# A change to a kernel

A Trainium2 kernel in Tile. Each change is traced through the code before it is run; then its result is given, and at the end why.

## The inputs

From the reference program:

~~~python
D_MODEL = 1024
BATCH = 1
SEQ = 1024
DEPTH = 1
GRID_W = 64
CTX_LEN = 256
N_MOD = 6
EPS = 1e-6
NEG_INF = -1e30
HEAD_DIM = 64
NA_WIDTH = D_MODEL // 2
NA_HEADS = NA_WIDTH // HEAD_DIM
LRU_WIDTH = D_MODEL // 4
LRU_HEADS = 4
LRU_BLOCK = LRU_WIDTH // LRU_HEADS
SC_WIDTH = D_MODEL - NA_WIDTH - LRU_WIDTH
COL_Q = 0
COL_K = COL_Q + NA_WIDTH
COL_V = COL_K + NA_WIDTH
COL_RX = COL_V + NA_WIDTH
COL_RG = COL_RX + LRU_WIDTH
COL_SB = COL_RG + LRU_WIDTH
COL_SC = COL_SB + SC_WIDTH
COL_SX = COL_SC + SC_WIDTH
IN_WIDTH = COL_SX + SC_WIDTH
LRU_CONV = 4
LRU_CONV_LEFT = 2
RG_C = 8.0
SC_CONV = 3
SC_CONV_LEFT = 1
WIN_R = 8
WIN_C = 16
Q_COLS = 16
K_COLS = 32
N_EXPERTS = 16
N_GROUPS = 4
E_PER_GROUP = N_EXPERTS // N_GROUPS
TOP_K = 2
D_EXPERT = 512
kernel_name = 'hybrid_na_rglru_shortconv_moe_dit'
~~~

The reference program's inputs, by name, type and shape:

~~~text
x: float32 [1, 1024, 1024]
c: float32 [1, 1024]
ctx: float32 [1, 256, 1024]
c_ctx: float32 [1024]
w_ada: float32 [1, 1024, 6144]
b_ada: float32 [1, 6144]
norm_mix_g: float32 [1, 1024]
w_in: float32 [1, 1024, 2816]
lru_conv_w: float32 [1, 4, 256]
lru_conv_b: float32 [1, 256]
rg_w: float32 [1, 2, 2, 4, 64, 64]
rg_b: float32 [1, 2, 2, 256]
rg_lam: float32 [1, 2, 256]
na_rpb: float32 [1, 8, 15, 31]
sc_conv_w: float32 [1, 3, 256]
sc_conv_b: float32 [1, 256]
mix_out_g: float32 [1, 1024]
w_out: float32 [1, 1024, 1024]
norm_ffn_g: float32 [1, 1024]
w_router: float32 [1024, 16]
b_router: float32 [16]
w_gate: float32 [1, 16, 1024, 512]
w_up: float32 [1, 16, 1024, 512]
w_down: float32 [1, 16, 512, 1024]
final_g: float32 [1024]
~~~

## The kernel

This version passes the check below. Parts that the changes do not touch are left out, as marked.

~~~python
from contextlib import ExitStack
import numpy as np
import concourse.bass as bass
import concourse.tile as tile
from concourse import mybir
F32 = mybir.dt.float32
F32R = mybir.dt.float32r
I32 = mybir.dt.int32
U32 = mybir.dt.uint32
AF = mybir.ActivationFunctionType
ALU = mybir.AluOpType
AX = mybir.AxisListType
PSUM = bass.MemoryType.PSUM
DRAM = bass.MemoryType.DRAM
P = 128
D = 1024
KD = D // P
T = 1024
C = 256
TA = T + C
TL = T + 2 * P
NE = 16
# ... lines 23 to 35 left out
def rev(ap):
    dims = [list(d) for d in ap.ap]
# ... lines 38 to 46 left out
class Kernel:
    def __init__(self, tc, a, dbg=None):
        self.tc, self.nc, self.a, self.dbg = tc, tc.nc, a, dbg or {}
        self.V, self.S, self.G, self.E = self.nc.vector, self.nc.scalar, self.nc.gpsimd, self.nc.tensor
# ... lines 51 to 55 left out
    def load(self, out, in_, eng=None):
        return (eng or self.nc.sync).dma_start(out=out, in_=in_)
# ... lines 58 to 64 left out
    def rsqrt_mean(self, ms, n):
        self.V.tensor_scalar(ms, ms, 1.0 / n, EPS, op0=ALU.mult, op1=ALU.add)
        self.G.tensor_tensor(out=ms, in0=ms, in1=self.half[:, 0:1].to_broadcast(list(ms.shape)), op=ALU.pow)
    def run(self):
        tc, nc, a, V = self.tc, self.nc, self.a, self.V
        with ExitStack() as es:
            const = es.enter_context(self.pool("const", bufs=1))
            dram = es.enter_context(self.pool("dram", space=DRAM, bufs=1))
            vec = const.tile([P, P], F32, name="vec")
            V.memset(vec, 0.0)
            self.load(vec[0:V_N, :], a["vecs"])
            cst = self.cst = const.tile([P, C_N], F32, name="cst")
            self.load(cst, a["cst"])
            self.vec = vec
# ... lines 79 to 82 left out
            self.vt = const.tile([P, P], F32, name="vt")
# ... lines 84 to 86 left out
            self.over, self.done, self.order, self.cnts = (const.tile([1, n], I32, name=c) for c, n in (
                ("over", NE), ("done", NE), ("order", NE), ("cnts", 7)))
# ... lines 89 to 92 left out
            self.mod_d = dram.tile([4, D], F32, name="mod_d")
            self.acc_d = dram.tile([T + P, D], F32, name="acc_d")
            self.h2_d = dram.tile([T, D], F32, name="h2_d")
            self.list_d = dram.tile([NE * TL, 2], I32, name="list_d")
# ... lines 97 to 117 left out
    def start(self):
        a, V, S, G, E = self.a, self.V, self.S, self.G, self.E
        ident, vt, sil = self.ident, self.vt, self.sil
        self.win, self.ws, self.acc = {}, {}, {}
        with self.pool("xp", side="right") as xp:
# ... lines 123 to 142 left out
            E.transpose(pv[:, 0:P], self.vec, ident)
            V.tensor_copy(vt, pv[:, 0:P])
            sg = self.lc
            S.activation(sg, vt[:, 0:16], AF.Exp, scale=-1.0)
            V.tensor_scalar_add(sg, sg, 1.0)
            V.reciprocal(sg, sg)
            V.tensor_mul(sil, vt[:, 0:16], sg)
# ... lines 150 to 162 left out
            def weigh(j):
# ... lines 164 to 168 left out
                for w, k0 in ((1, KA + KG), (0, 0)):
                    V.tensor_scalar_mul(mc[w], wk(k0), sv(w, k0))
                    for k in range(k0 + 1, KV):
                        V.scalar_tensor_tensor(out=mc[w], in0=wk(k), scalar=sv(w, k), in1=mc[w], op0=ALU.mult, op1=ALU.add)
                for k in range(KA, KA + KG):
                    G.tensor_scalar_mul(mt[0][:, 0], wk(k), sv(1, k))
                    G.tensor_add(out=mc[1], in0=mc[1], in1=mt[0][:, 0])
                for k in range(KA):
                    G.tensor_add(out=mc[1], in0=mc[1], in1=mt[1][:, k])
# ... lines 178 to 187 left out
            def mods(j, pm):
                md = xp.tile([P, 2, 2], F32, name="md", bufs=2)
                V.tensor_tensor(out=md, in0=pm, in1=vt[:, V_BA + j:V_BA + 16:8, None].to_broadcast([P, 2, 2]), op=ALU.add)
                am = xp.tile([P, 2], F32, name="am", bufs=3)
                V.tensor_scalar(am, md[:, 1, :], 1.0, vt[:, V_GM + j:V_GM + j + 1], op0=ALU.add, op1=ALU.mult)
# ... lines 193 to 221 left out
            self.split_w(0, G)
# ... lines 223 to 227 left out
            self.split_w(1, G)
# ... lines 229 to 265 left out
    def steps(self, i, g, k0, k1):
# ... lines 267 to 271 left out
        for k in range(k0, k1):
            r = self.hc[k] if g == 2 else self.h[k][:, :, o:o + n]
            for q, (l, m) in enumerate(((whi, 0), (whi, 1), (wlo, 0))):
                self.E.matmul(ps[:, 0:n], l[:, k, :], r[:, m, :], start=(k == 0 and q == 0), stop=(k == KD - 1 and q == 2))
        return o, n, ps[:, 0:n]
    def lru_consts(self):
        a, V, S, G, vt, lc = self.a, self.V, self.S, self.G, self.vt, self.lc
        z, u, s, q = (lc[:, 4 * i:4 * i + 4] for i in range(4))
        V.tensor_scalar_mul(z, vt[:, V_LAM:V_LAM + 4], -1.0)
        V.scalar_tensor_tensor(out=u, in0=z, scalar=-1.0, in1=z, op0=ALU.mult, op1=ALU.min)
# ... lines 282 to 292 left out
        V.scalar_tensor_tensor(out=q, in0=q, scalar=2.0, in1=z, op0=ALU.mult, op1=ALU.add)
        V.tensor_scalar_mul(lc[:, 0:4], q, 4.0)
        V.tensor_scalar_mul(lc[:, 4:8], q, -4.0)
        V.tensor_scalar_mul(self.hb, vt[:, V_RB:V_RB + 8], 0.5)
        gw = self.gw = self.vp.tile([P, 8, P], F32, name="gw", bufs=1)
        G.memset(gw, 0.0)
# ... lines 299 to 301 left out
    def inproj(self, hc_es):
        a, V, S, G, E = self.a, self.V, self.S, self.G, self.E
        vt, lc, hb, ones, ident = self.vt, self.lc, self.hb, self.ones, self.ident
# ... lines 305 to 310 left out
        def pump(*queues):
            for tasks in queues:
                for t in list(tasks):
                    if next(t, 0) == 0:
# ... lines 315 to 318 left out
        def conv(ch, rx):
            xc = free.pop(0)
            xcs[ch] = xc
            V.tensor_scalar(xc[:, 0:LW], rx[:, 0:LW], vt[:, V_CW + ch:V_CW + ch + 1], vt[:, V_CB + ch:V_CB + ch + 1],
                            op0=ALU.mult, op1=ALU.add)
            for k in range(1, 4):
                w = vt[:, V_CW + 2 * k + ch:V_CW + 2 * k + ch + 1]
                V.scalar_tensor_tensor(out=xc[:, 0:LW], in0=rx[:, k:k + LW], scalar=w, in1=xc[:, 0:LW], op0=ALU.mult, op1=ALU.add)
            free.append(rx)
        def lru(ch, d):
# ... lines 329 to 331 left out
            bufs = [free.pop(0) for _ in range(4)]
# ... lines 333 to 343 left out
            V.scalar_tensor_tensor(out=ti, in0=ti, scalar=1.0, in1=xc[:, 0:n], op0=ALU.add, op1=ALU.mult)
            yield 1
            S.activation(tr, av, AF.Square)
            V.scalar_tensor_tensor(out=th, in0=tr, scalar=1.0, in1=th, op0=ALU.add, op1=ALU.mult)
# ... lines 348 to 351 left out
            V.tensor_tensor_scan(out=r(tr[:, 1026:1282]), data0=r(av[:, 1026:1282]), data1=r(ti[:, 1026:1282]), initial=0.0,
                                 op0=ALU.mult, op1=ALU.add)
            h0 = tr[:, 1026:1027] if d else tr[:, 1281:1282]
            V.tensor_tensor_scan(out=r(th[:, 0:T]), data0=r(av[:, 0:T]), data1=r(ti[:, 0:T]), initial=h0,
                                 op0=ALU.mult, op1=ALU.add)
            yield 1
            if d:
                y = ylru[ch]
                G.tensor_add(out=y[:, 0:T], in0=y[:, 0:T], in1=th[:, 0:T])
# ... lines 361 to 365 left out
        def lrus():
            for _ in range(1):
# ... lines 368 to 371 left out
        def gelu(ch, x):
# ... lines 373 to 377 left out
            V.tensor_scalar(w, w, 0.044715, 1.0, op0=ALU.mult, op1=ALU.add)
            G.tensor_mul(out=w, in0=w, in1=xv)
            yield 1
            S.activation(w, w, AF.Tanh, scale=GELU_C)
            V.scalar_tensor_tensor(out=w, in0=w, scalar=1.0, in1=xv, op0=ALU.add, op1=ALU.mult)
# ... lines 383 to 386 left out
        def norm(ys, base):
            while len(free) < 4 or (base == 0 and not all(gelu_done)):
                yield 1
            sq = [free.pop(0) for _ in ys]
            for ch in range(2):
                S.activation(sq[ch][:, 0:T], ys[ch][:, 0:T], AF.Square)
            G.tensor_add(out=sq[0][:, 0:T], in0=sq[0][:, 0:T], in1=sq[1][:, 0:T])
# ... lines 394 to 399 left out
            V.tensor_scalar(rc, pn, 1.0 / 256, EPS, op0=ALU.mult, op1=ALU.add)
            G.tensor_tensor(out=rc, in0=rc, in1=self.half[:, 0:1].to_broadcast([P, 8]), op=ALU.pow)
            yield 1
            hl = [[sq[ch], free.pop(0)] for ch in range(2)]
            for hh in range(2):
                pr = self.psu.tile([P, 512], F32, name="ps")
                for t in range(4):
                    E.matmul(pr[:, t * P:(t + 1) * P], rc[:, hh * 4 + t:hh * 4 + t + 1].to_broadcast([P, P]), ident,
                             start=True, stop=True)
                for ch in range(2):
                    y = ys[ch][:, hh * 512:hh * 512 + 512]
                    V.scalar_tensor_tensor(out=y, in0=y, scalar=vt[:, V_MG + base + ch:V_MG + base + ch + 1],
# ... lines 412 to 425 left out
        def mod_rows():
# ... lines 427 to 436 left out
            for p in range(4):
                acc = self.mo.tile([P, D], F32, name="macc")
                row = self.mo.tile([1, D], F32, name="mrow")
                self.load(row, a["b_row"][:, (p + 2) * D:(p + 3) * D])
                for k in range(KD):
# ... lines 442 to 445 left out
                    else:
                        V.scalar_tensor_tensor(out=acc, in0=wa, scalar=self.sil[:, k:k + 1], in1=acc, op0=ALU.mult, op1=ALU.add)
# ... lines 448 to 452 left out
                G.tensor_sub(out=lo, in0=acc, in1=hi.bitcast(F32))
                yield 1
                for hh in range(2):
                    cs = slice(hh * 512, hh * 512 + 512)
                    pr = self.psu.tile([P, 512], F32, name="ps")
                    for i, x in enumerate((hi, lo)):
                        E.matmul(pr[0:1, :], one, x[:, cs], start=(i == 0), stop=(i == 1))
                    V.tensor_add(row[:, cs], pr[0:1, :], row[:, cs])
                self.load(self.mod_d[p:p + 1, :], row)
                yield 1
        def bias_table():
            for ty, s in enumerate((15, 7, -1)):
# ... lines 465 to 488 left out
        rxs = [free.pop(0) for _ in range(2)]
# ... lines 490 to 509 left out
        for ch in range(2):
            pb, sx = free.pop(0), free.pop(0)
            p, y = pb, sx
            V.memset(p[:, 0:1], 0.0)
            V.memset(p[:, T + 1:T + 2], 0.0)
            b = 2 + 3 * ch
            block(b, lambda g, o, n, ps: S.copy(sx[:, o:o + n], ps))
            block(b + 1, lambda g, o, n, ps: V.tensor_mul(p[:, 1 + o:1 + o + n], ps, sx[:, o:o + n]))
            V.tensor_scalar(y[:, 0:T], p[:, 0:T], vt[:, V_SW + ch:V_SW + ch + 1], vt[:, V_SB + ch:V_SB + ch + 1],
                            op0=ALU.mult, op1=ALU.add)
            for k in range(1, 3):
                w = vt[:, V_SW + 2 * k + ch:V_SW + 2 * k + ch + 1]
                V.scalar_tensor_tensor(out=y[:, 0:T], in0=p[:, k:k + T], scalar=w, in1=y[:, 0:T], op0=ALU.mult, op1=ALU.add)
            block(b + 2, lambda g, o, n, ps: V.tensor_mul(y[:, o:o + n], ps, y[:, o:o + n]))
            ysc[ch] = y
            free.append(pb)
        gx = [free.pop(0) for _ in range(2)]
        side.append(norm(ysc, 2))
        for ch in range(2):
            x = gx[ch]
            block(8 + ch, lambda g, o, n, ps: S.copy(x[:, o:o + n], ps))
            side.append(gelu(ch, x))
        side.append(norm(ylru, 0))
        def ev_v(ch):
            pend = []
            def transposes():
                o, n, vT = pend.pop()
                pt = self.pst.tile([P, 512], F32, name="pt")
                for i in range(n // P):
                    E.transpose(pt[:, i * P:(i + 1) * P], vT[:, i * P:(i + 1) * P], ident)
                nb = n // P
                vo = vos[0][:, 0:T].bitcast(F32R).rearrange("p (b j d) -> p b j d", j=2, d=64)
                vos.append(vos.pop(0))
                pv = pt[:, 0:n].rearrange("p (b d) -> p b d", d=64)
                S.copy(vo[:, 0:2 * nb, 0, :], pv)
                V.tensor_sub(vo[:, 0:2 * nb, 1, :], pv, vo[:, 0:2 * nb, 0, :].bitcast(F32))
                self.load(self.v_d[o:o + n, 2 * ch:2 * ch + 2].rearrange("(b p) h j d -> p b (h j d)", p=P),
                          vo[:, 0:2 * nb].rearrange("p (b h) j d -> p b (h j d)", h=2).bitcast(F32))
            def ev(g, o, n, ps):
                if pend:
                    transposes()
                vT = self.vp.tile([P, 512], F32, name="vT", bufs=2)
                S.copy(vT[:, 0:n], ps)
                pend.append((o, n, vT))
            return ev, transposes
        flush = None
        vos = [free.pop(0) for _ in range(3)]
        for ch in range(4):
            ev, fl = ev_v(ch)
            def evac(g, o, n, ps):
                nonlocal flush
                if g == 0 and flush:
                    flush()
                    flush = None
                ev(g, o, n, ps)
            block(10 + ch, evac)
            flush = fl
        flush()
# ... lines 568 to 573 stand in the diff
        for ch in range(4):
            def ev(g, o, n, ps):
                for b in range(2):
                    h, r, q = 2 * ch + b, slice(64 * b, 64 * b + 64), slice(64 - 64 * b, 128 - 64 * b)
                    kx = self.kxc[h // 4][:, h % 4] if g == 2 else self.kx[h][:, o:o + n]
                    S.copy(kx[r], ps[r])
                    V.tensor_sub(kx[q], ps[r], kx[r].bitcast(F32))
            block(14 + ch, ev)
        drain(late)
        hc_es.close()
        qp = self.kq_es.enter_context(self.pool("qp", side="right", bufs=1))
        qs = [lambda dt, i=i: qp.tile([P, D], dt, name=f"q{i}") for i in range(16)]
        self.qs = [[qs[8 * j + i](F32R) for i in range(8)] for j in range(2)]
        self.kq = ks[:8] + qs[8:15] + qs[:8] + qs[15:] + ks[8:]
        self.ep = self.ep_es.enter_context(self.pool("ep", side="right", bufs=1))
        self.masks, self.bts = {}, []
        self.bias_tile(self.ep)
        self.mask(0)
        self.bias(0)
        for ch in range(4):
            def ev(g, o, n, ps):
                for b in range(2):
                    qh, ql = (x[2 * ch + b] for x in self.qs)
                    r = slice(64 * b, 64 * b + 64)
                    hv = tiled(qh[r], g)
                    S.copy(hv, grid(ps[r]))
                    V.tensor_sub(tiled(ql[r], g), grid(ps[r]), hv.bitcast(F32))
            block(18 + ch, ev)
            for b in range(2):
                r, q = slice(64 * b, 64 * b + 64), slice(64 - 64 * b, 128 - 64 * b)
                for x in self.qs:
                    x = x[2 * ch + b].bitcast(F32)
                    self.load(x[q], x[r])
    def bias_tile(self, pool):
        bt = pool.tile([P, 2, D], F32, name=f"bt{len(self.bts)}")
        self.G.memset(bt[:, :, 384:640], 0.0)
        self.bts.append(bt)
    def mask(self, n):
        self.masks[n] = self.ep.tile([P, 2, 384], F32, name="mask")
        for g in range(2):
            self.load(self.masks[n][:, g], self.a["mask"][3 * g + TY[n]])
    def bias(self, p):
        n, h, bt = p // 4, 2 * (p % 4), self.bts[p % 2]
        for g in range(2):
            o = (128, 0)[g]
            v = bass.AP(tensor=bt.tensor, offset=bt[:, g, 0:1].offset, ap=[list(bt.ap[0]), [640, 2], [1, 384]])
            self.load(v, self.b_d[h:h + 2, TY[n], :, o:o + 384].rearrange("h p k -> p h k"))
            self.G.tensor_add(out=v, in0=v, in1=self.masks[n][:, g:g + 1].to_broadcast([P, 2, 384]))
    def attention(self):
        a, V, S, G, E = self.a, self.V, self.S, self.G, self.E
        ident = self.ident
        ii = self.cst[:, C_II:C_II + 64]
        self.bp_es, self.ps_es = ExitStack(), ExitStack()
        bp = self.bp_es.enter_context(self.pool("bp", bufs=1))
        self.block = lambda i, dt: bp.tile([P, D], dt, name=f"block{i}")
        self.blocks = [None] * 8
        self.bias_tile(self.ep_es.enter_context(self.pool("ep2", side="right", bufs=1)))
# ... lines 631 to 633 left out
        with self.pool("ap") as ap:
            grow = ap.tile([P, 512], F32, name="grow", bufs=1)
            vc = ap.tile([P, 2, 8, P], F32R, name="vc", bufs=1)
            vws, ys, lss, pys, phs, sms, pts, pvs, yTs = ({} for _ in range(9))
# ... lines 638 to 645 left out
            def scores(u, g):
# ... lines 647 to 658 left out
                V.tensor_tensor_reduce(out=sm, in0=ps[:, all_], in1=self.bts[(u // 2) % 2][:, g, b0:b0 + 640], op0=ALU.add,
# ... lines 660 to 678 left out
            def values(u, part):
# ... lines 680 to 688 left out
                for q, (pp, m, w, b0, b1) in enumerate(jobs):
# ... lines 690 to 695 left out
                    else:
                        x = pp[:, 0, b0]
                        mv = bass.AP(tensor=x.tensor, offset=x.offset, ap=[list(x.ap[0]), [(5 + b1 - b0) * P, 2], [1, P]])
# ... lines 699 to 703 left out
            def back(u):
                n, h = divmod(u, 8)
                if h % 4 == 0:
                    pys[n] = psy.tile([P, 2, 4, 64], F32, name="py")
# ... lines 708 to 711 left out
                if h % 4 == 3:
# ... lines 713 to 715 left out
                    V.tensor_tensor(out=ys[n].rearrange("p g (h d) -> p g h d", d=64)[:, :, hs], in0=pys[n],
                                    in1=ls[:, :, hs, None].to_broadcast([P, 2, 4, 64]), op=ALU.mult)
            nms = {}
            def norm(n, g):
                y = ys[n][:, g]
                self.show("yna", y, 2 * n + g)
                ms = nms[n, g] = ap.tile([P, 1], F32, name="ms")
                S.activation(ap.tile([P, 640], F32, name="sm", bufs=3)[:, 0:512], y, AF.Square, accum_out=ms)
                self.rsqrt_mean(ms, 512)
            def norm2(n, g):
                y = ys[n][:, g]
                V.scalar_tensor_tensor(out=y, in0=y, scalar=nms.pop((n, g)), in1=grow, op0=ALU.mult, op1=ALU.mult)
            def norm3(n, g):
                y = ys[n][:, g]
                yn = self.block(4, F32R) if n == 3 and g else ap.tile([P, D], F32R, name="yn", bufs=1)
                yn = [yn[:, j * 512:j * 512 + 512].rearrange("p (b q) -> p b q", q=P) for j in range(2)]
                pt = pss.tile([P, 1024], F32, name="ps")
                for b in range(4):
                    E.transpose(pt[:, b * P:(b + 1) * P], y[:, b * P:(b + 1) * P], ident)
                yv = [t.rearrange("p b q -> p (b q)") for t in yn]
                self.split(yv[0], yv[1], pt[:, 0:512])
                c = (2 * n + g) * P
                for j in range(2):
                    self.load(self.y_d[j][0:512, c:c + P].rearrange("(b p) q -> p b q", p=P), yn[j].bitcast(F32))
            self.load(vc.bitcast(F32), self.v_d[T:TA].rearrange("(b p) h j d -> p b h (j d)", p=P))
            windows(0)
            self.load(grow, a["mg"][:, 0:512].to_broadcast([P, 512]))
            last = 32
            for g in range(2):
                expo(0, g, scores(0, g))
            for u in range(last + 2):
                n, h = divmod(u, 8)
                if h == 4 and n < 3:
                    self.mask(n + 1)
                    windows(n + 1)
                if h % 2 == 1 and (u + 3) // 2 < 16:
                    self.bias((u + 3) // 2)
                for g in range(2):
                    mx = scores(u + 1, g) if u + 1 < last else None
                    sub = turn(u, g) if u < last else None
                    if mx is not None and g == 0:
                        expo(u + 1, g, mx)
                    if 1 <= u <= last:
                        values(u - 1, g)
                        if g:
                            copy_y(u - 1)
                    if mx is not None and g:
                        expo(u + 1, g, mx)
                    if sub:
                        sub()
                    if g == 0 and u >= 2:
                        back(u - 2)
                    if n > 0:
                        step = {(2, 0): (norm, 0), (2, 1): (norm, 1), (3, 0): (norm2, 0), (3, 1): (norm3, 0),
                                (4, 0): (norm2, 1), (4, 1): (norm3, 1)}.get((h, g))
                        if step:
                            step[0](n - 1, step[1])
                self.wout_step(u)
            for g in range(2):
                norm(3, g)
# ... lines 776 to 792 stand in the diff
                self.load(self.blocks[k], a["w_out"][k * P:(k + 1) * P, :])
        if u >= 26:
            k = u - 26
            hi, lo, raw = self.kq[k](F32R), self.kq[15 + k](F32R), self.blocks[k % 4]
            if k % 2 or k == 6:
                self.split(hi, lo, raw)
            else:
                self.G.tensor_copy(hi, raw)
                self.G.tensor_sub(lo, raw, hi.bitcast(F32))
            if k < 4:
                self.load(raw, a["w_out"][(k + 4) * P:(k + 5) * P, :])
            self.whi.append(hi)
            self.wlo.append(lo)
        if u == 30:
            self.mix_load(0, [self.kq[i] for i in (8, 9, 10)])
        if u == 31:
            self.ep_es.close()
# ... lines 810 to 839 stand in the diff
            sl = slice(it * P, (it + 1) * P)
            if bufs is None:
                bufs = [lambda dt, c=c: self.op.tile([P, D], dt, name=c, bufs=1) for c in ("ys0", "ys1", "xt")] if it % 2 \
                    else self.kq[23:]
            ys, xt = [f(F32R) for f in bufs[:2]], bufs[2](F32)
            ys = [y.rearrange("p (k q) -> p k q", q=P) for y in ys]
            for j in range(2):
                self.load(ys[j].bitcast(F32), self.y_d[j][:, sl].rearrange("(k p) q -> p k q", p=P))
            self.load(xt, natural(self.a["x"], it))
            self.ins[it] = ys, xt
    def wout(self, it, halves=(0, 1), k0=0, k1=KD):
        ys = self.ins[it][0]
        for hh in halves:
            cs = slice(hh * 512, hh * 512 + 512)
            if k0 == 0:
                self.po[hh] = self.ps[0].tile([P, D], F32, name="ps")[:, 0:512]
            for k in range(k0, k1):
                for i, (y, w) in enumerate(((0, self.whi), (0, self.wlo), (1, self.whi))):
                    self.E.matmul(self.po[hh], ys[y][:, k, :], w[k][:, cs],
                                  start=(k == 0 and i == 0), stop=(k == KD - 1 and i == 2))
    def residual(self, it):
        V, G, xt, po, row = self.V, self.G, self.ins[it][1], self.po, self.rows[0]
        x1 = self.x1 = self.kq[11](F32) if it == 0 else self.block(9, F32) if it == 1 else self.op.tile([P, D], F32, name="x1")
        for hh in range(2):
            cs = slice(hh * 512, hh * 512 + 512)
            V.tensor_tensor(out=x1[:, cs], in0=po[hh], in1=row[:, cs], op=ALU.mult)
            yield
            V.tensor_add(out=x1[:, cs], in0=x1[:, cs], in1=xt[:, cs])
            if hh:
                self.show("x1", x1, slice(it * P, (it + 1) * P))
            yield
    def mixout(self):
        tc, nc, a, V, S, G, E = self.tc, self.nc, self.a, self.V, self.S, self.G, self.E
        cst, ident, ones, rows = self.cst, self.ident, self.ones, self.rows
        list_d = self.list_d
        pss, psv, psy = self.ps
        op = self.op = self.op_es.enter_context(self.pool("op2", side="right"))
        bp = self.bp_es.enter_context(self.pool("bp2", bufs=1))
        first8 = self.block
        self.block = lambda i, dt: bp.tile([P, D], dt, name=f"block{i}") if i > 7 else first8(i, dt)
        self.blocks[4:] = [self.block(i, F32) for i in range(4, 11)]
        self.raws = self.blocks[:9]
        self.los, self.his = [], []
        osum = op.tile([P, NE], F32, name="osum", bufs=4)
        V.memset(osum, 0.0)
        state = dict(osum=osum)
        scat = []
        first = Weights(self, 0)
        self.queue, self.ws = [first], [first]
        pc = psv.tile([P, NE], F32, name="pv")
        E.matmul(pc, ones, self.sws, start=True, stop=True)
        V.tensor_add(self.br, self.br, pc)
        x1s, xTs, h2s, mss, routed, hots = {0: self.x1}, {}, {}, {}, {}, {}
        def norm(it, residual=()):
            h2 = h2s[it] = op.tile([P, D], F32, name="h2")
            ms = op.tile([P, 2], F32, name="ms", bufs=3)
            for hh in range(2):
                cs = slice(hh * 512, hh * 512 + 512)
                if residual:
                    for _ in range(2):
                        next(residual)
# ... lines 901 to 909 left out
            for hh in range(2):
                cs = slice(hh * 512, hh * 512 + 512)
                V.scalar_tensor_tensor(out=h2[:, cs], in0=x1[:, cs], scalar=ms, in1=rows[2][:, cs], op0=ALU.mult, op1=ALU.mult)
                yield
                (V if it == 7 else G).tensor_add(out=h2[:, cs], in0=h2[:, cs], in1=rows[1][:, cs])
                yield
        def after(n, task):
            for _ in range(n):
                yield
            yield from task
        def together(*tasks):
            tasks = list(tasks)
            while tasks:
                for t in list(tasks):
                    if next(t, 0) == 0:
                        tasks.remove(t)
# ... lines 926 to 932 left out
        def logits(xT):
            pl = psv.tile([P, NE], F32, name="pv")
            for k in range(KD):
                E.matmul(pl, xT[:, k, :], self.wr[:, k, :], start=(k == 0), stop=(k == KD - 1))
            return pl
        def route(it, pl):
            q = op.tile([P, 12, NE], F32, name="q", bufs=3)
# ... lines 940 to 948 left out
            V.tensor_tensor_reduce(out=lg, in0=lg, in1=self.br, op0=ALU.add, op1=ALU.min, scale=-1.0, scalar=3.0e38, accum_out=c[:, 0:1])
# ... lines 950 to 957 left out
            for i, a0, a1 in ((0, pg[:, :, 0::2], pg[:, :, 1::2]), (2, pg[:, :, 0:2], pg[:, :, 2:4]), (4, pg[:, :, 0:2], rev(pg[:, :, 2:4]))):
                V.tensor_tensor(out=s6[:, :, i:i + 2], in0=a0, in1=a1, op=ALU.add)
                yield
            V.tensor_reduce(out=sc[:, 0:4], in_=s6, axis=AX.X, op=ALU.max)
# ... lines 962 to 966 left out
            V.tensor_scalar(t1, cst[:, C_GRP:C_GRP + 16], ix[:, 0, 0:1], -0.5, op0=ALU.is_equal, op1=ALU.add)
# ... lines 968 to 974 left out
            for j, oh in enumerate((oh1, oh2)):
                V.tensor_scalar(oh, cst[:, C_I16:C_I16 + 16], ix[:, 1, j:j + 1], None, op0=ALU.is_equal)
                yield
            V.tensor_tensor(out=oo, in0=oh1, in1=oh2, op=ALU.add)
            yield
            on = op.tile([P, NE], F32, name="osum", bufs=4)
            V.tensor_tensor(out=on, in0=state["osum"], in1=oo, op=ALU.add)
            yield
            V.tensor_tensor(out=c[:, 7:8], in0=w8[:, 0:1], in1=w8[:, 1:2], op=ALU.add)
# ... lines 984 to 986 left out
            rec = op.tile([P, 2, 2], I32, name="rec", bufs=3)
            V.tensor_copy(rec[:, :, 0], self.tok[:, it:it + 1].to_broadcast([P, 2]))
# ... lines 989 to 992 left out
            state["osum"] = on
        def rank(it):
            q, c, rec, before = routed.pop(it)
            oo, rk = q[:, 6, :], q[:, 7, :]
            pk = psy.tile([P, NE], F32, name="py")
            E.matmul(pk, cst[:, C_TRI:C_TRI + P], oo, start=True, stop=False)
            E.matmul(pk, ones, before, start=False, stop=True)
            for _ in range(8):
                yield
            V.tensor_tensor(out=rk, in0=pk, in1=cst[:, C_E:C_E + 16], op=ALU.add)
            yield
            if it >= 6:
                hot = hots[it] = op.tile([P, P], F32, name="hot")
                V.tensor_scalar(hot, self.slot, rk[:, 0:1], oo[:, 0:1], op0=ALU.is_equal, op1=ALU.mult)
                yield
            for j in range(2):
                oh = q[:, 4 + j, :]
                V.tensor_tensor_reduce(out=oh, in0=oh, in1=rk, op0=ALU.mult, op1=ALU.add, scale=1.0, scalar=0.0, accum_out=c[:, 8 + j:9 + j])
                yield
                si = op.tile([P, 1], I32, name=f"si{j}")
                G.tensor_copy(si, c[:, 8 + j:9 + j])
                st = nc.gpsimd.indirect_dma_start(
                    out=list_d, out_offset=bass.IndirectOffsetOnAxis(ap=si[:, 0:1], axis=0),
                    in_=rec[:, j, :], in_offset=None)
                for x in scat:
                    tc.declare_no_dep(st.ins, x.ins, reason="slots are unique")
                scat.append(st)
        together(norm(0))
        self.mix_load(2)
        for it in range(1, 8):
            if it == 3:
                self.los, self.his = ([self.kq[i](F32R) for i in c] for c in ((8, 9, 10), (11, 12, 13)))
                self.xgs = [self.block(9, F32), self.blocks[10], self.kq[14](F32)]
                for x in self.xgs:
                    G.memset(x, 0.0)
            if it > 1:
                self.load(natural(self.acc_d[0:T], it - 1), self.x1)
            self.load(natural(self.h2_d, it - 1), h2s[it - 1])
            self.fetches(1)
            if it == 1:
                xTs[0] = op.tile([P, KD, P], F32, name="xT")
            self.wout(it, (0,), 0, 5)
            turn(x1s.pop(it - 1), xTs[it - 1], (0, 1) if it == 1 else (1,))
            self.wout(it, (0,), 5)
            own = norm(it, self.residual(it))
            for _ in range(2):
                next(own)
            xT = xTs[it] = op.tile([P, KD, P], F32, name="xT")
            together(route(it - 1, logits(xTs.pop(it - 1))))
            if it < 7:
                self.wout(it, (1,), 0, 4)
                next(own)
                turn(x1s[it], xT, (0,))
                self.wout(it, (1,), 4)
                together(own, rank(it - 1))
                self.mix_load(it + 2)
                if it > 3:
# ... lines 1050 to 1081 stand in the diff
                E.matmul(xp[:, k * P:(k + 1) * P], x[:, k * P:(k + 1) * P], m,
                         start=(first and k % 4 == 0), stop=(last and k % 4 == 3))
        pick(self.xgs[0], ident, True)
        pick(h2s[6], hots[6])
        together(route(7, pl))
        self.load(natural(self.acc_d[0:T], 7), self.x1)
        self.load(natural(self.h2_d, 7), h2s[7])
        r7 = rank(7)
# ... lines 1090 to 1097 stand in the diff
        V.tensor_copy(cn, pc[0:1, :])
        V.tensor_copy(self.cnts[:, 0:2], cn[:, 0:2])
        self.show("cnt", cn)
        self.op_es.close()
        self.show("list", list_d.bitcast(F32))
        self.show("h2", self.h2_d)
    def fetches(self, n=99, eng=None):
        while n and self.queue and self.raws:
            w = self.queue[0]
            raw = self.raws.pop(0)
            self.load(raw, self.a["w_moe"][w.e, w.next], eng)
            w.raw.append(raw)
            w.next += 1
            n -= 1
            if w.next == 12:
                self.queue.pop(0)
    def places(self, buf):
        V, cst, cn, N = self.V, self.cst, self.cn, NE - 2
        dn, key, rk = (buf[0:1, 16 * i:16 * i + n] for i, n in enumerate((NE, N, N)))
        g1, g2 = (buf[0:1, i:i + N * N].rearrange("o (p e) -> o p e", e=N) for i in (256, 512))
        fix = lambda c: cst[0:1, c:c + N]
        inner, outer = (lambda x: x[:, None, :].to_broadcast([1, N, N])), (lambda x: x[:, :, None].to_broadcast([1, N, N]))
        V.scalar_tensor_tensor(out=key, in0=cn[:, 2:], scalar=16.0, in1=fix(C_TIE), op0=ALU.mult, op1=ALU.add)
        V.tensor_tensor(out=g1, in0=inner(key), in1=outer(key), op=ALU.is_gt)
        V.tensor_reduce(out=rk, in_=g1, axis=AX.X, op=ALU.add)
        V.tensor_tensor(out=g1, in0=inner(rk), in1=outer(fix(C_POS)), op=ALU.is_equal)
        for dst, x, c in ((self.order[:, 2:], fix(C_I16 + 2), 0), (self.cnts[:, 2:6], cn[:, 2:], ASK - 2)):
            V.tensor_tensor(out=g2, in0=g1, in1=inner(x), op=ALU.mult)
            V.tensor_reduce(out=key, in_=g2, axis=AX.X, op=ALU.add)
            V.tensor_copy(dst, key[:, c:c + dst.shape[1]])
        V.tensor_tensor(out=g2, in0=g1, in1=outer(fix(C_CAP)), op=ALU.mult)
        V.tensor_reduce(out=key, in_=g2.rearrange("o p e -> o e p"), axis=AX.X, op=ALU.add)
        V.memset(dn, 2.0 * P)
        V.tensor_copy(dn[:, 2:], key)
        V.tensor_copy(self.done, dn)
        V.scalar_tensor_tensor(out=dn, in0=dn, scalar=-1.0, in1=cn, op0=ALU.mult, op1=ALU.add)
        V.tensor_scalar_max(dn, dn, 0.0)
        V.tensor_copy(self.over, dn)
        V.tensor_reduce(out=rk[:, 0:1], in_=dn, axis=AX.X, op=ALU.max)
        V.tensor_copy(self.cnts[:, 6:], rk[:, 0:1])
    def gather(self, rec, xg, m=P, src=None):
        self.nc.gpsimd.indirect_dma_start(
            out=xg[0:m], out_offset=None, in_=self.h2_d if src is None else src,
            in_offset=bass.IndirectOffsetOnAxis(ap=rec[0:m, 0:1], axis=0), bounds_check=T - 1, oob_is_err=False)
    def experts(self):
        tc, nc, a, V, S, G, E = self.tc, self.nc, self.a, self.V, self.S, self.G, self.E
        ident, acc_d, list_d = self.ident, self.acc_d, self.list_d
        gather = self.gather
        with self.pool("me", side="right", bufs=1) as me, ExitStack() as pes:
            xgs = self.xgs
            x00 = me.tile([P, KD, P], F32R, name="xT00")
            row5 = me.tile([P, D], F32, name="row5")
            x1x = [me.tile([P, KD, P], F32R, name="xT10"), me.tile([P, KD, P], F32R, name="xT11")]
            x01 = me.tile([P, KD, P], F32R, name="xT01")
            xTs = [[x00, x01], x1x]
            recs = me.tile([P, NE, 2, 2], I32, name="recs")
            HALF = P // 2
# ... lines 1155 to 1167 left out
            ws[0].preps(12)
# ... lines 1169 to 1172 left out
            def scatter(rec, y, m=P):
                nc.gpsimd.indirect_dma_start(
                    out=acc_d, out_offset=bass.IndirectOffsetOnAxis(ap=rec[0:m, 0:1], axis=0),
                    in_=y[0:m], in_offset=None, compute_op=ALU.add)
# ... lines 1177 to 1193 left out
            def silu(t, g, u):
                S.activation(t, g, AF.Tanh, scale=0.5)
                V.scalar_tensor_tensor(out=t, in0=t, scalar=1.0, in1=g, op0=ALU.add, op1=ALU.mult)
                V.tensor_mul(t, t, u)
            class Tile:
# ... lines 1199 to 1201 left out
                def gate_up(self, half, k0=0, k1=KD):
                    if k0 == 0:
                        self.pg[half] = psg.tile([P, 512], F32, name=f"{self.name}{half}")
                    for k in range(k0, k1):
                        for i, (x, m) in enumerate(TERMS):
# ... lines 1207 to 1218 left out
                def down(self, c, half):
                    if half == 0 and c == 0:
                        self.py = [psy.tile([P, 512], F32, name="py") for _ in range(2)]
                    for f in (2 * half, 2 * half + 1):
                        for i, (x, m) in enumerate(TERMS):
# ... lines 1224 to 1231 left out
            class Half(Tile):
                def pair(self, ps, x, hi, lo, first, last):
                    E.matmul(ps[0:HALF] if not first else ps, x[:, 0:HALF] if not first else x, lo if not first else hi,
                             start=first, stop=False)
                    E.matmul(ps if not first else ps[0:HALF], x if not first else x[:, 0:HALF], hi if not first else lo,
# ... lines 1237 to 1259 left out
                def down(self, c, half):
                    if half == 0 and c == 0:
                        self.py = [psy.tile([P, 512], F32, name="py") for _ in range(2)]
# ... lines 1263 to 1286 left out
            lv = list_d.rearrange("(e j p) c -> e p j c", p=P, j=TL // P)
            expert = {0: 0, 1: 1}
            def look(i):
                if i < NE:
                    if i >= 2:
                        expert[i] = nc.values_load(self.order[0:1, i:i + 1], engines=(mybir.EngineType.SP,),
                                                   min_val=0, max_val=NE - 1)
# ... lines 1294 to 1296 left out
            def second(i):
                return xgs[1 + i % 2]
            def rows(i):
                return HALF if KINDS[i] == "H" or KINDS[i] == "I" and (i == 1 or i > 1 and RANKS[i - 2] < 7) else 0
            def ahead(i):
                if rows(i):
                    gather(rec(i, 1), second(i), rows(i))
            def later(i, n, w):
                with tc.If(n <= P + HALF) as small:
                    if not rows(i):
                        gather(rec(i, 1), second(i), HALF)
                        turn_half(second(i))
                    run(Half(rec(i, 1), None, w, "ph"))
                with small.Else():
                    gather(rec(i, 1), second(i))
                    run(Tile(rec(i, 1), turn(second(i), 1), w, "ph"))
            def overflow():
                w2 = xgs[2], yt
                xT, hT = xgs[1].rearrange("p (k t) -> p k t", t=P), ut.rearrange("p (k t) -> p k t", t=P)
                with tc.For_i(0, NE) as e:
                    n = nc.values_load(self.over[0:1, bass.ds(e, 1)], min_val=0, max_val=T - P)
                    with tc.If(n > 0):
                        o = nc.values_load(self.done[0:1, bass.ds(e, 1)], min_val=P, max_val=2 * P)
                        with tc.For_i(0, n, P) as j:
                            r = me.tile([P, 2], I32, name="rec")
                            self.load(r, list_d[bass.ds(e * TL + o + j, P), :])
                            gather(r, xgs[0])
                            for hh in range(2):
                                pt = pst.tile([P, 512], F32, name="pt")
                                for i in range(4):
                                    E.transpose(pt[:, i * P:(i + 1) * P], xgs[0][:, (hh * 4 + i) * P:(hh * 4 + i + 1) * P], ident)
# ... lines 1328 to 1341 left out
                            py = [psy.tile([P, 512], F32, name="py") for _ in range(2)]
# ... lines 1343 to 1347 left out
                            for c in range(2):
                                cs = slice(c * 512, c * 512 + 512)
                                V.scalar_tensor_tensor(out=xgs[0][:, cs], in0=py[c], scalar=r[:, 1:2].bitcast(F32),
                                                       in1=row5[:, cs], op0=ALU.mult, op1=ALU.mult)
                            scatter(r, xgs[0])
            look(0)
            look(1)
            self.load(row5, self.mod_d[3:4, :].to_broadcast([P, D]), S)
            gather(rec(1, 0), xgs[0])
# ... lines 1357 to 1369 left out
            for i in range(NE - 1):
# ... lines 1371 to 1400 left out
                if i:
                    x0 = turn(xgs[0], 0)
                    gather(rec(i + 2, 0), xgs[0]) if i + 2 < NE else None
# ... lines 1404 to 1423 left out
                else:
# ... lines 1425 to 1430 left out
                    if i and rows(i + 1):
                        turn_half(second(i + 1))
                    if not i:
                        x0 = turn(xgs[0], 0)
                        gather(rec(i + 2, 0), xgs[0])
# ... lines 1436 to 1442 left out
            w = ws[NE - 1]
# ... lines 1444 to 1447 left out
            i, accs = NE - 1, []
            scr, ms = ut, self.sil[:, 0:12]
            def acc(m):
                for _ in range(m):
# ... lines 1452 to 1475 left out
            def put(t, x):
                nc.gpsimd.indirect_dma_start(
                    out=out, out_offset=bass.IndirectOffsetOnAxis(ap=t.rec[:, 0:1], axis=0),
                    in_=x, in_offset=None, bounds_check=T - 1, oob_is_err=False)
            gather(rec(i, 1), second(i))
            t = Tile(rec(i, 0), x0, w, "pg")
            w.preps(12)
            fg = self.raws.pop(0)
            self.load(fg, a["final_g"].to_broadcast([P, D]))
# ... lines 1485 to 1489 left out
            gather(rec(i, 0), xgs[0], P, acc_d)
# ... lines 1491 to 1494 left out
            gather(rec(i, 1), xgs[1], P, acc_d)
# ... lines 1496 to 1505 left out
            last(t, xgs[0], 0, 8)
            last(t, xgs[0], 1, 8)
# ... lines 1508 to 1518 left out
            last(s, xgs[1], 0, 10)
# ... lines 1520 to 1522 left out
            put(t, xgs[0])
            last(s, xgs[1], 1, 10)
            put(s, xgs[1])
class Weights:
    def __init__(self, k, e):
        self.k, self.e, self.raw, self.parts, self.next, self.freed = k, e, [], [], 0, 0
# ... lines 1529 to 1536 left out
    def preps(self, n, eng=None):
        while len(self.parts) < n:
            self.split(eng)
# ... lines 1540 to 1551 left out
def _layout(i):
# ... lines 1553 to 1569 left out
    tok = np.arange(T, dtype=np.int32).reshape(2, 8, 4, 16).transpose(1, 3, 2, 0).reshape(P, 8)
    linit = np.zeros((NE * TL, 2), np.int32)
    linit[:, 0] = T + np.arange(NE * TL) % P
# ... lines 1573 to 1577 left out
    for g in range(2):
        for ty, n in enumerate((0, 1, 3)):
            ok = row_ok[8 * g:8 * g + 8, None, 4 * g:4 * g + 12, None] & col_ok[None, 16 * n:16 * n + 16, None, KS[n]:KS[n] + 32]
            mask[g, ty] = np.where(ok, 0.0, NEG)
    w_gu = np.concatenate([f["w_gate"][0], f["w_up"][0]], axis=2).reshape(NE, 8, P, D)
    w_moe = np.concatenate([w_gu, f["w_down"][0].reshape(NE, 4, P, D)], axis=1)
    return {
        "x": f["x"][0], "ctx": f["ctx"][0], "vecs": vecs, "w_ada": f["w_ada"][0], "b_row": f["b_ada"], "w_in": f["w_in"][0],
        "rg_w": f["rg_w"][0], "rpb": rpb, "mask": mask.reshape(6, P, 384), "w_out": f["w_out"][0],
        "mg": f["mix_out_g"], "gf": f["norm_ffn_g"], "w_router": f["w_router"], "b_router": f["b_router"].reshape(1, NE),
        "w_moe": w_moe, "final_g": f["final_g"].reshape(1, D),
        "cst": cst, "tok": tok, "linit": linit, "slot": np.arange(P, dtype=np.float32)[None],
    }
def kernel(**inputs):
# ... lines 1592 to 1599 left out
    for i, (shape, dtype) in enumerate(_OUTS):
# ... lines 1601 to 1606 left out
~~~

## The check

Each version is built for the chip and then run in the instruction-level simulator with its race detector on. The run must end, and the outputs must be finite and agree with the reference within bounds. A version can fail by a data race, a semaphore race, a deadlock, NaN or inf, wrong values, a read of memory that it has not written, or a refusal by the build. The simulator fills memory that was never written with NaN and refuses most reads of bytes that still belong to an earlier tile. Tile gives a tile its slot at its first write; tiles of one tag take their slots in the order in which the code first writes them, while other ready work may be reordered; a deadlock over slots is found when the kernel is built. The race detector takes semaphore waits and drains, with what follows from them, as order. Queue order serves between TensorE's matmuls and transposes, except in the row-tile case below; on another engine it does not order a compute instruction's write after an earlier compute instruction's read, whatever the distance. It also counts as data races, when nothing orders them, two engines on one PSUM bank and 32-partition quadrant, reads included; two matmuls from different row tiles of one tiling mode into one bank and quadrant; and two Pool instructions in which different Q7 cores both read or both write the same 16 partitions, the cores being counted from each operand's start partition. A wait on an engine's compute instruction covers its earlier compute instructions. Most reads of SBUF or PSUM bytes last written under another tensor's name are refused, padding included.

## Change 1, to the kernel above

~~~diff
--- before.py
+++ after.py
@@ -568,6 +568,9 @@
         drain(side)
         gp_es.close()
         kp = self.kq_es.enter_context(self.pool("kp", side="right", bufs=1))
+        self.wr = self.vec.rearrange("p (k e) -> p k e", e=NE)
+        self.cols = vt[:, 0:24].rearrange("p (j k) -> p j k", j=3)
+        self.br, self.sws, self.tok = vt[:, 24:40], vt[:, 40:56], vt[:, 56:64].bitcast(I32)
         ks = [lambda dt, i=i: kp.tile([P, D], dt, name=f"k{i}") for i in range(10)]
         self.kx = [ks[i](F32R) for i in range(8)]
         self.kxc = [ks[8 + i](F32R).rearrange("p (h c) -> p h c", c=C) for i in range(2)]
@@ -776,17 +779,24 @@
             self.wout(0)
             for g in range(2):
                 norm2(3, g)
+            V.scalar_tensor_tensor(out=self.rows[2], in0=self.rows[2], scalar=1.0, in1=self.gf, op0=ALU.add, op1=ALU.mult)
+            norm3(3, 0)
             for _ in self.residual(0):
                 pass
+            norm3(3, 1)
             self.load(natural(self.acc_d[0:T], 0), self.x1)
-            for g in range(2):
-                norm3(3, g)
     def wout_step(self, u):
         a = self.a
         if u == 16:
             self.load(self.acc_d[T:T + P, :], a["x"][0:P, :])
             self.load(natural(self.h2_d, 7), natural(a["x"], 7))
             self.whi, self.wlo, self.ins, self.po = [], [], {}, {}
+            self.load(self.wr, a["w_router"].rearrange("(k p) e -> p k e", p=P))
+            self.load(self.br, a["b_router"].to_broadcast([P, NE]))
+            for j, row in enumerate((self.mod_d[1], self.mod_d[2], a["gf"][0])):
+                self.load(self.cols[:, j], row.rearrange("(k p) -> p k", p=P))
+            self.load(self.tok, a["tok"])
+            self.load(self.list_d, a["linit"])
         if u == 25:
             self.blocks[:4] = [self.block(i, F32) for i in range(4)]
             for k in range(4):
@@ -810,30 +820,19 @@
             self.op_es = ExitStack()
             op = self.op = self.op_es.enter_context(self.pool("op", side="right", bufs=1))
             self.rows = [op.tile([P, D], F32, name=f"row{r}") for r in range(3)]
-            self.wr = op.tile([P, KD, NE], F32, name="wr")
-            self.br = op.tile([P, NE], F32, name="br")
-            self.tok = op.tile([P, 8], I32, name="tok")
             self.gf = self.kq[11](F32)
             for r, t in enumerate(self.rows):
                 self.load(t, self.mod_d[r:r + 1, :].to_broadcast([P, D]))
             self.load(self.gf, a["gf"].to_broadcast([P, D]))
             self.mix_load(1, [self.kq[i] for i in (12, 13, 14)])
-            self.load(self.wr, a["w_router"].rearrange("(k p) e -> p k e", p=P))
-            self.load(self.br, a["b_router"].to_broadcast([P, NE]))
-            cols = self.cols = op.tile([P, 3, KD], F32, name="cols")
-            for j, row in enumerate((self.mod_d[1], self.mod_d[2], a["gf"][0])):
-                self.load(cols[:, j], row.rearrange("(k p) -> p k", p=P))
-            self.load(self.tok, a["tok"])
             self.slot = op.tile([P, P], F32, name="slot")
             self.load(self.slot, a["slot"].to_broadcast([P, P]))
-            self.load(self.list_d, a["linit"])
-        if u == 33:
+        if u == 24:
             V, cols, wr = self.V, self.cols, self.wr
-            V.scalar_tensor_tensor(out=self.rows[2], in0=self.rows[2], scalar=1.0, in1=self.gf, op0=ALU.add, op1=ALU.mult)
             V.scalar_tensor_tensor(out=cols[:, 1], in0=cols[:, 1], scalar=1.0, in1=cols[:, 2], op0=ALU.add, op1=ALU.mult)
-            sw, self.sws = (self.op.tile(list(n), F32, name=c) for c, n in (("sw", (P, KD, NE)), ("sws", (P, NE))))
-            V.tensor_tensor(out=sw, in0=wr, in1=cols[:, 0, :, None].to_broadcast([P, KD, NE]), op=ALU.mult)
-            V.tensor_reduce(out=self.sws, in_=sw.rearrange("p k e -> p e k"), axis=AX.X, op=ALU.add)
+            V.tensor_scalar_mul(self.sws, wr[:, 0, :], cols[:, 0, 0:1])
+            for k in range(1, KD):
+                V.scalar_tensor_tensor(out=self.sws, in0=wr[:, k, :], scalar=cols[:, 0, k:k + 1], in1=self.sws, op0=ALU.mult, op1=ALU.add)
             V.tensor_tensor(out=wr, in0=wr, in1=cols[:, 1, :, None].to_broadcast([P, KD, NE]), op=ALU.mult)
     def mix_load(self, it, bufs=None):
         if it < 8:
@@ -1050,32 +1049,26 @@
                     first.preps(it - 3)
         early = op.tile([P, 2], I32, name="early", bufs=1)
         self.load(early, list_d[0:P])
-        self.gather(early, self.xgs[0])
         self.queue.append(Weights(self, 1))
         self.ws.append(self.queue[-1])
         for k in range(0, KD, 2):
             self.wout(it, (1,), k, k + 2)
             self.his += self.whi[k:k + 2]
             self.los += self.wlo[k:k + 2]
-            if k == 0:
-                first.preps(4, V)
             if k == 2:
                 next(own)
                 turn(x1s[7], xT, (0,))
-                first.preps(5, V)
         r6 = rank(6)
         next(r6)
-        for _ in range(3):
+        for _ in range(5):
             next(own)
         turn(x1s[7], xT, (1,))
+        self.gather(early, self.xgs[0])
+        first.preps(4, V)
         pl = logits(xT)
         for _ in range(10):
             next(r6)
-        next(own)
-        next(own)
-        first.preps(7, G)
         together(own)
-        together(r6)
         xp = self.xp = pss.tile([P, D], F32, name="ps")
         def pick(x, m, first=False, last=False):
             for k in range(KD):
@@ -1090,8 +1083,8 @@
         for _ in range(11):
             next(r7)
         pick(h2s[7], hots[7], False, True)
-        together(r7)
-        first.preps(10, V)
+        together(r6, r7)
+        first.preps(7, V)
         pc = psy.tile([P, NE], F32, name="py")
         E.matmul(pc, ones, state["osum"], start=True, stop=True)
         cn = self.cn = self.lc[0:1, 0:NE]
~~~

### Trace

1. Hunks in order.
- Line 568: `self.wr` becomes a view of `vec`. `self.cols`, `self.br`, `self.sws` and `self.tok` become views of `vt` columns 0:24, 24:40, 40:56 and 56:64.
- Line 776: the `rows[2]` update moves behind `wout(0)`. `norm3(3, 0)` goes before `residual(0)` and `norm3(3, 1)` after it (tags `ps`, `yn`, `block4`, `q11`). The loads of `wr`, `br`, `cols`, `tok` and `list_d` move to `u == 16`.
- Line 810: the op tiles `wr`, `br`, `tok`, `cols`, `sw` and `sws` go. The column arithmetic moves from `u == 33` to `u == 24`, and `sws` becomes a chain.
- Line 1050: the `early` gather is delayed, preps are fewer and later, five `next(own)` replace three, and `together(r6)` is delayed.
- Line 1083: `together(r6, r7)`, then `first.preps(7, V)`.

2. Shapes of the views. `vec` is [128, 128] fp32; `"p (k e) -> p k e"` with e=16 gives [128, 8, 16], the shape of the removed `wr`. The `vt` ranges 24 + 16 + 16 + 8 = 64 columns are disjoint and inside [128, 128]. `cols` is [128, 3, 8], as before. `tok` is 8 columns, 4 bytes each, bitcast to I32, matching int32 `a["tok"]`. `vt` is the local name already bound at the head of `inproj`, so no name is missing.

3. Are the old contents of `vec` and `vt` still needed when the loads at `u == 16` overwrite them? `vec` is read by `E.transpose(pv[:, 0:P], self.vec, ident)` in `start`. `vt` is read in `mods`, `lru_consts`, `conv`, the short convolution and inproj's `norm` (`vt[:, V_MG + base + ch...]`). The side tasks end at `drain(side)` and the late ones at `drain(late)`, both in `inproj`. Creating the views writes nothing. Attention's `norm2` scales by `grow`, not by `vt`. In the printed mixout and experts lines `sil`, `lc` and `cst` appear, never old `vt` columns. The left-out lines of attention cannot be checked. The loads stay under the tensor names `vec` and `vt`, and Tile orders a write after earlier reads of a tile.

4. Who writes each new view before its first read? At `u == 16`: `self.load(self.wr, ...)` fills all 128 columns, `br` is filled by broadcast, `cols[:, j]` for j = 0, 1, 2, and `tok`. The source rows `mod_d[1]` and `mod_d[2]` are stored by `mod_rows` for p = 1, 2; `mod_d` is a DRAM tile, so the read is ordered after those stores. `sws` is first written by `V.tensor_scalar_mul(self.sws, wr[:, 0, :], cols[:, 0, 0:1])` and only then read as `in1`. Every byte read has a writer.

5. Arithmetic at `u == 24`. `wout_step(u)` runs for u = 0..33, so 16 precedes 24. k = 0: sws = wr0·shift0; k = 1 adds wr1·shift1; k = 7 adds the last. That is the former sum over k of `wr * cols[:, 0]`. Only afterwards does `V.tensor_tensor(out=wr, in0=wr, in1=cols[:, 1, ...])` scale `wr`, so the chain sees raw router weights, as `sw` did. `cols[:, 1]` was formed before that. Scalars are [P, 1] fp32 operands and all inputs start at partition 0, legal for VectorE; the quadrant hazard named by the Trainium skill's VectorE page needs different start quadrants. These are same-engine read-after-writes, which that page says need a wait; Tile inserts its semaphores from the tracked accesses.

6. `rows[2]` and `gf`. `gf` is `kq[11]`, loaded in the op block, and `x1` for it = 0 is also `self.kq[11](F32)`, one slot. If the last read of `gf` stood after `residual(0)`, that would be a cycle. The `scalar_tensor_tensor` reading `self.gf` stands before `for _ in self.residual(0)`, so the first write of `x1` merely waits for it. `rows[2]` is next read in mixout's `norm`, after this.

7. Does `norm3(3, 0)` deadlock over `ps`? `wout(0)` writes two `ps` tiles, po[0] and po[1]. The `pt` of `norm3(3, 0)` is a third of that tag. In the old code residual came first. With two slots, `pt` would wait for po[0], whose last read is `V.tensor_tensor(out=x1[:, cs], in0=po[hh], ...)`, later in the code. That instruction needs po, `rows[0]` and the `q11` slot, and none of these comes from `norm3`. It is ready work and may be placed earlier, if VectorE's order is left to the scheduler. The order of first writes (po0, po1, pt, pt) is unchanged. With more slots there is no wait. Likely no cycle follows.

8. The `yn` of (3, 0) uses the single `yn` slot, and (3, 1) uses `block(4, F32R)`. `blocks[4:]` in mixout makes `block4` again after the store, ordered by slot release. The stores go to columns 768 and 896 of `y_d`, whose reads by `mix_load` come later or from other columns.

9. `list_d` initialisation at u = 16 precedes every scatter, which begin in `rank(0)` in mixout. `declare_no_dep` joins only scatters, so each scatter still follows the init load.

10. Generator counts in the tail. `own`: formerly 3, then two more, then `together`; now 5, then `together`. The number is identical, so no exhaustion, and `turn(x1s[7], xT, (1,))` now runs with more of `x1` done, not less. `r6`: 1 + 10 = 11 resumptions. Its yields are eight, then rk (9), hot (10), ttr j=0 (11). So `hots[6]` exists when `pick(h2s[6], hots[6])` runs. `r7` likewise gets 11 before `pick(h2s[7], hots[7], ...)`.

11. Suspended `r6` across `route(7)`: can a tag wrap onto live data? `q` and `rec` have bufs=3; its 5, 6, 7 coexist, and 5 was ended in `together(own, rank(it - 1))` at it = 6. The `pk` of `r6` was last read by rk before suspension. In `together(r6, r7)` the first trip writes r6's `si0`, scatters, does ttr j=1, then r7's `si0`; the second trip writes each `si1`. Even with one `si0` slot, r7's write waits on r6's scatter alone, already issued. Both end before `op_es.close()`, so experts see all records.

12. The gather move. `early` is loaded at the old place, before the r6 scatters, so its content is unchanged; ranks through 5 are in it. Row data for listed tokens is stored in `h2_d` (tile 6 at it = 7). The gather still precedes `pick(self.xgs[0], ident, True)`, and `xgs` was zeroed at it = 3.

13. Preps: 3 by the end of the loop, then 4 and 7 instead of up to 10. `his` and `los` get all eight extra pairs before `preps(4, V)`, so supply is larger. `ws[0].preps(12)` finishes the rest. The split body is left out; fewer calls ask for no more raw blocks at any earlier time.

14. Forecast: no fault found. The riskiest new access is the overwrite of `vt` at `u == 16` while inproj's norms need its gains; `drain(side)` closes it on the printed lines. Remaining doubt lies in left-out lines that might read `vt` or `vec` later, and in the wait of `norm3`'s `pt` behind po. A pass is expected.

Verdict before the run: it passes the check (chance of passing: 82 in 100).

### Result

The version passed the check. It also gave the right result on a Trainium2 chip.

## Why change 1 passed

A near version deadlocked:

~~~text
DeadlockException: Deadlock detected!
Tile q11_5121 (needed by I-5122, InstTensorTensor from kernel.py::864) is waiting for a slot of tag 'q11' (without tag= or offset=, a tile's tag is its name) of pool 'qp' (bufs=1); all of that tag's slots are held by q11_4997.
If the tiles on a line above must be live at the same time, raise bufs= for their tag or give some of them another tag.
  line 1596, in kernel: with tile.TileContext(nc) as tc:
~~~

From that version to this one:

~~~diff
--- before.py
+++ after.py
@@ -780,10 +780,10 @@
             for g in range(2):
                 norm2(3, g)
-            for g in range(2):
-                norm3(3, g)
+            V.scalar_tensor_tensor(out=self.rows[2], in0=self.rows[2], scalar=1.0, in1=self.gf, op0=ALU.add, op1=ALU.mult)
+            norm3(3, 0)
             for _ in self.residual(0):
                 pass
+            norm3(3, 1)
             self.load(natural(self.acc_d[0:T], 0), self.x1)
-            V.scalar_tensor_tensor(out=self.rows[2], in0=self.rows[2], scalar=1.0, in1=self.gf, op0=ALU.add, op1=ALU.mult)
     def wout_step(self, u):
         a = self.a
~~~

The place easiest to break is the single slot behind `self.kq[11]`. `self.gf = self.kq[11](F32)` holds tag `q11`, and `residual(0)` takes the next tile of it through `self.kq[11](F32) if it == 0`. The printed pool `qp` has bufs=1. So the last read of `gf`, the `V.scalar_tensor_tensor(out=self.rows[2], ... in1=self.gf, ...)`, must stand before the residual's first write of `x1`, and here it does.

In the near version that line stood after `self.load(natural(self.acc_d[0:T], 0), self.x1)`. Its message says `q11_5121`, needed by the InstTensorTensor I-5122, waits for the slot held by `q11_4997`. Line 864 of that version, counted through the printed lines and the diffs, is the residual's `V.tensor_tensor(out=x1[:, cs], in0=po[hh], ...)`, so `q11_5121` is `x1`; the tile of that tag written just before it is `gf`, so `q11_4997` is `gf`. The message gives the rule: all slots of the tag are held. The code gives the reason: the read that releases `gf` came after the write that needed its slot. In the kernel before the change the same read ran at `u == 33`, before the residual.

The near version also placed both `norm3` calls before the residual. The message names no `ps` tile, so that difference is not shown to matter. The build gave no program, so nothing reached a chip.

The trace in hindsight. Step 6 decided it: it says a `gf` read after `residual(0)` "would be a cycle", and the near run shows that cycle. Recounted and sound: 34 trips of `wout_step`, 64 `vt` columns, 11 resumptions of `r6`, and `own` 1 + 5 against 1 + 3 + 2.

Step 10's "more of `x1` done" is not shown: the kernel before the change passed with this `turn` after 1 + 3 resumptions, and the lines of `own` that would tell what the two extra ones do are left out. Step 7 rests on a guess: the `ps` slot count is not printed, and "may be placed earlier" is not shown. In the near version, placing the read later was not rescued by reordering. The pass settles that `pt` behind `po` does not deadlock. Steps 3 and 13 lean on left-out lines; the pass settles the doubt about later readers of `vt` and `vec` for the checked run.

To carry over. When a change moves the last read of a tile whose one-slot tag is taken again by a later tile, and that read and the later tile's first write run on one engine whose order is not left to the scheduler, check that this read stands in the code before that first write.
